# A change to a kernel

A Trainium2 kernel in Tile. Each change is traced through the code before it is run; then its result is given, and at the end why.

## The inputs

From the reference program:

~~~python
D_MODEL = 1024
BATCH = 1
SEQ = 512
DEPTH = 1
DEC_BATCH = 1
DEC_SEQ = 1024
PAST_LEN = 128
N_FOURIER_GROUPS = 4
FOURIER_GROUP_DIM = 128
FOURIER_WIDTH = N_FOURIER_GROUPS * FOURIER_GROUP_DIM
N_RET_HEADS = 8
RET_QK_DIM = 64
RET_V_DIM = 128
RET_QK_WIDTH = N_RET_HEADS * RET_QK_DIM
RET_V_WIDTH = N_RET_HEADS * RET_V_DIM
CHUNK = 128
ROPE_THETA = 10000.0
D_FF = 2816
CONV_WIDTH = 3
NORM_EPS = 1e-6
GN_EPS = 1e-5
IN_SPLITS = [FOURIER_WIDTH, RET_QK_WIDTH, RET_QK_WIDTH, RET_V_WIDTH, RET_V_WIDTH, D_MODEL, D_MODEL]
IN_WIDTH = sum(IN_SPLITS)
kernel_name = "hybrid_fnet_retention_convglu_encoder"
_drawn_inputs = setup_inputs
def setup_inputs(seed: int = 0) -> dict:
    key = jax.random.key(seed)
    ks = jax.random.split(key, 16)
    f32 = jnp.float32
    gamma0 = 1.0 - 2.0 ** (-5.0 - np.arange(N_RET_HEADS, dtype=np.float32))
    logit0 = jnp.asarray(np.log(gamma0 / (1.0 - gamma0)).astype(np.float32))
    decay_logit = logit0[None, None, :] + 0.05 * jax.random.normal(ks[7], (DEPTH, 2, N_RET_HEADS), f32)
    return {
        "x_prompt": jax.random.normal(ks[0], (BATCH, SEQ, D_MODEL), f32),
        "x_sample": jax.random.normal(ks[1], (DEC_BATCH, DEC_SEQ, D_MODEL), f32),
        "norm1_g": 1.0 + 0.02 * jax.random.normal(ks[2], (DEPTH, D_MODEL), f32),
        "w_in": jax.random.normal(ks[3], (DEPTH, D_MODEL, IN_WIDTH), f32) * D_MODEL ** -0.5,
        "w_four_proj": jax.random.normal(ks[4], (DEPTH, FOURIER_WIDTH, D_MODEL), f32) * FOURIER_WIDTH ** -0.5,
        "w_ret_proj": jax.random.normal(ks[5], (DEPTH, RET_V_WIDTH, D_MODEL), f32) * RET_V_WIDTH ** -0.5,
        "w_out": jax.random.normal(ks[6], (DEPTH, D_MODEL, D_MODEL), f32) * D_MODEL ** -0.5,
        "ret_decay_logit": decay_logit,
        "norm2_g": 1.0 + 0.02 * jax.random.normal(ks[8], (DEPTH, D_MODEL), f32),
        "w_up": jax.random.normal(ks[9], (DEPTH, D_MODEL, 2 * D_FF), f32) * D_MODEL ** -0.5,
        "conv_w": jax.random.normal(ks[10], (DEPTH, CONV_WIDTH, D_FF), f32) * CONV_WIDTH ** -0.5,
        "conv_b": 0.01 * jax.random.normal(ks[11], (DEPTH, D_FF), f32),
        "w_down": jax.random.normal(ks[12], (DEPTH, D_FF, D_MODEL), f32) * D_FF ** -0.5,
        "final_norm_g": 1.0 + 0.02 * jax.random.normal(ks[13], (D_MODEL,), f32),
    }
def setup_inputs(seed=0):
    import zlib
    import numpy as np
    out = dict(_drawn_inputs(seed))
    spreads = {}
    factors = {'norm1_g': 3.409, 'norm2_g': 4.077, 'conv_b': 23.395, 'final_norm_g': 7.509}
    for name, (base, spread) in spreads.items():
        noise = np.random.default_rng([zlib.crc32(name.encode()), seed]).standard_normal(out[name].shape)
        drawn = base * np.exp(spread * noise) if base else spread * noise
        out[name] = __import__('jax').numpy.asarray(drawn.astype(out[name].dtype))
    for name, factor in factors.items():
        out[name] = (out[name] * factor).astype(out[name].dtype)
    return out
~~~

## The kernel

This version passes the check below.

~~~python
from contextlib import ExitStack
import numpy as np
import concourse.bass as bass
from concourse import mybir
F32 = mybir.dt.float32
F32R = mybir.dt.float32r
AF = mybir.ActivationFunctionType
ALU = mybir.AluOpType
PSUM = bass.MemoryType.PSUM
DRAM = bass.MemoryType.DRAM
P = 128
KD = 8
TC = 512
FF = 22
HEADS = 8
EPS = 1e-6
GN_EPS = 1e-5
LOG2E = 1.4426950408889634
SEQS = ((0, 4, 0, 1), (4, 8, 1, 2))
SL_F, SL_GA, SL_GRET, SL_QKV, SL_GB = 0, 4, 12, 20, 36
SL_RP, SL_WO, SL_UP, SL_DN = 44, 52, 60, 104
N_SLABS = 126
FAST = {0: (), 2: (1, 3, 5, 7), 3: (0, 2, 3, 5, 6)}
C_ID, C_CS, C_POS, C_SEL, C_END = 0, 128, 256, 260, 388
R_A1, R_A2, R_COS, R_SIN, R_END = 0, 128, 256, 512, 1024
V_G1, V_G2, V_GF, V_CW, V_CB, V_DL, V_END = 0, 8, 16, 24, 90, 112, 128
def emit(ctx, tc, x, wsl, wfour, tab, cst, rcst, vec, out):
    nc = tc.nc
    const = ctx.enter_context(tc.tile_pool(name="const", bufs=1))
    dram = ctx.enter_context(tc.tile_pool(name="spill", bufs=1, space=DRAM))
    upool = ctx.enter_context(tc.tile_pool(name="u", bufs=24))
    psp = ctx.enter_context(tc.tile_pool(name="ps", bufs=8, space=PSUM))
    def bank(cols=512):
        t = psp.tile([P, 512], F32, name="bank", tag="bank")
        return t if cols == 512 else t[:, :cols]
    cs = const.tile([P, C_END], F32, name="cs")
    vc = const.tile([P, V_END], F32, name="vc")
    ones = const.tile([P, 1], F32, name="ones")
    nc.gpsimd.memset(ones, 1.0)
    warm = const.tile([P, 1], F32, name="warm")
    nc.scalar.activation(warm, ones, AF.Identity)
    mhalf = const.tile([P, 8], F32, name="mhalf")
    nc.gpsimd.memset(mhalf, -0.5)
    two = const.tile([P, 1], F32, name="two")
    nc.gpsimd.memset(two, 2.0)
    ident = cs[:, C_ID:C_ID + P]
    nc.sync.dma_start(vc, vec)
    def spill(name):
        return dram.tile([P, TC], F32, name=name, tag=name)
    ma_d = [[spill(f"ma{n}_{t}") for t in range(3)] for n in range(KD)]
    sb_d = [[spill(f"sb{n}_{t}") for t in range(3)] for n in range(KD)]
    og_d = [[spill(f"og{n}_{t}") for t in range(3)] for n in range(KD)]
    x2_d = [[spill(f"xx{n}_{t}") for t in range(3)] for n in range(KD)]
    def utile(kind, dtype=F32R):
        return upool.tile([P, TC], dtype, name=kind, tag=kind)
    def split(h, l, src):
        nc.scalar.copy(h, src)
        nc.vector.tensor_tensor(l, src, h.bitcast(F32), op=ALU.subtract)
    state = {}
    def tmp(name):
        pool, tag, bufs = state["tmp"]
        return pool.tile([P, TC], F32, name=name, tag=tag, bufs=bufs)
    def wtiles():
        r = wpool.tile([P, 1152], F32, name="wr", tag="wr", bufs=2)
        state["turn"] += 1
        pool, n = (state["wx"], 1) if state["wx"] and state["turn"] % 5 == 4 or state["turn"] < 0 else (wpool, 4)
        return (r, *(pool.tile([P, 1032], F32R, name=x, tag=x, bufs=n) for x in ("wl", "wh")))
    def slab(src, cols=1024):
        r, l, h = wtiles()
        nc.sync.dma_start(r[:, :cols], src)
        split(h[:, :cols], l[:, :cols], r[:, :cols])
        return h, l
    def slab_piece(src, k, r, hl):
        if r is None:
            r, *lh = wtiles()
            hl = lh[::-1]
        c = slice(k * 256, (k + 1) * 256)
        nc.sync.dma_start(r[:, c], src[:, c])
        split(hl[0][:, c], hl[1][:, c], r[:, c])
        return r, hl
    def wslab(i):
        return slab(wsl[i])
    def mm3(o, lh, ll, rh, rl, first, last):
        nc.tensor.matmul(o, lh, rh, start=first, stop=False)
        nc.tensor.matmul(o, ll, rh, start=False, stop=False)
        nc.tensor.matmul(o, lh, rl, start=False, stop=last)
    def proj_steps(ps, w, act):
        for k in range(KD):
            c = slice(k * P, (k + 1) * P)
            mm3(ps, w[0][:, c], w[1][:, c], act[0][k], act[1][k], k == 0, k == KD - 1)
            if k in (2, 5):
                yield
    def proj(w, act):
        ps = bank()
        for _ in proj_steps(ps, w, act):
            pass
        return ps
    def rstd_cols(acc, n=4):
        ps = bank(n)
        for c in range(n):
            nc.tensor.matmul(ps[:, c:c + 1], acc[:, c * P:(c + 1) * P], ones, start=True, stop=True)
        v = const.tile([P, 4], F32, name="nv", tag="nv", bufs=1)[:, :n]
        r = const.tile([P, 4], F32, name="nr", tag="nr", bufs=9)[:, :n]
        nc.vector.tensor_scalar(v, ps, 1.0 / 1024.0, EPS, op0=ALU.mult, op1=ALU.add)
        nc.gpsimd.tensor_tensor(r, v, mhalf[:, 0:n], op=ALU.pow)
        return r
    def rstd_rows(r, n=4):
        ps = bank()
        for c in range(n):
            nc.tensor.matmul(ps[:, c * P:(c + 1) * P], r[:, c:c + 1].broadcast_to([P, P]), ident,
                             start=True, stop=True)
        return ps
    class SumSq:
        def __init__(self, first=None, pool=False):
            self.acc, self.first, self.pool = None, first, pool
        def add(self, src, pool=False):
            sq = (self.first if self.acc is None and self.first is not None else tmp("sq"))[:, :src.shape[1]]
            if self.pool or pool:
                nc.gpsimd.tensor_tensor(sq, src, src, op=ALU.mult)
            else:
                nc.scalar.activation(sq, src, AF.Square)
            if self.acc is None:
                self.acc = sq
            else:
                (nc.gpsimd if self.pool else nc.vector).tensor_tensor(self.acc, self.acc, sq, op=ALU.add)
    wpool = ctx.enter_context(tc.tile_pool(name="w", bufs=4, reuse_waits="tile"))
    bctx = ExitStack()
    rc = bctx.enter_context(tc.tile_pool(name="rc", bufs=1, reuse_waits="tile"))
    state.update(wx=bctx.enter_context(tc.tile_pool(name="wx", bufs=1, reuse_waits="tile")), turn=-1)
    fctx = ExitStack()
    pqp = fctx.enter_context(tc.tile_pool(name="pq", bufs=1, side="right", reuse_waits="tile"))
    f1ctx = ExitStack()
    fp = f1ctx.enter_context(tc.tile_pool(name="f1", bufs=13, side="right", reuse_waits="tile"))
    state["tmp"] = fp, "f2", 13
    u = [None] * 3
    rcol, rrow = [None] * 3, [None] * 3
    class Prep:
        def __init__(self, t):
            self.t = t
            self.ss = SumSq(rc.tile([P, R_END], F32, name="rs", tag="rs")[:, :TC] if t == 0 else None, t == 2)
            self.xs = []
            u[t] = ([], [])
        def fetch(self):
            k = len(self.xs)
            if self.t == 1:
                xs = tmp("xs")
            else:
                xs = pqp.tile([P, 516], F32, name="xs", tag=f"pq1{k // 4}{k // 2 % 2}{'hl'[k % 2]}")[:, :TC]
            nc.sync.dma_start(xs, x[self.t, len(self.xs)])
            self.xs.append(xs)
        def scale(self):
            k = len(u[self.t][0])
            xs = self.xs[k]
            g = vc[:, V_G1 + k:V_G1 + k + 1]
            h, l = utile("uh"), utile("ul")
            nc.scalar.activation(h, xs, AF.Identity, scale=g)
            nc.vector.scalar_tensor_tensor(l, xs, g, h.bitcast(F32), op0=ALU.mult, op1=ALU.subtract)
            u[self.t][0].append(h)
            u[self.t][1].append(l)
        def square(self, k):
            self.ss.add(self.xs[k], self.t == 1 and k % 2 == 1)
            self.xs[k] = None
        def cols(self):
            rcol[self.t] = rstd_cols(self.ss.acc)
        def rows(self):
            ps = rstd_rows(rcol[self.t])
            rrow[self.t] = rc.tile([P, TC], F32, name=f"rrow{self.t}")
            nc.scalar.copy(rrow[self.t], ps)
    def f_slab(pr, kk):
        return wslab(SL_F + 2 * pr + kk)
    def f_mm(ps, g, t, k):
        c = slice((k % 4) * 256 + g % 2 * P, (k % 4) * 256 + (g % 2 + 1) * P)
        w = wf[g // 2][k // 4]
        mm3(ps, w[0][:, c], w[1][:, c], u[t][0][k], u[t][1][k], k == 0, k == KD - 1)
    ft = {}
    def f_evac(t, g, ps):
        ft[t, g] = fp.tile([P, TC], F32, name="ft", tag="f2")
        nc.scalar.copy(ft[t, g], ps)
    def f_proj(t, g):
        ps = bank()
        for k in range(KD):
            f_mm(ps, g, t, k)
        f_evac(t, g, ps)
    pq = {}
    z64 = [[fp.tile([P, n, 4], F32R, name=f"z64{i}{n}", bufs=1) for i in range(2)] for _, n, _, _ in SEQS]
    def channel_dft(si, pr):
        c0, ncs, t0, nt = SEQS[si]
        zt = []
        for c2 in range(ncs // 2):
            ps = bank()
            zh = fp.tile([P, 512], F32R, name="zh", tag="f2")
            zl = fp.tile([P, 512], F32R, name="zl", tag="f2")
            for j in range(2):
                c = 2 * c2 + j
                b = slice(j * 256, (j + 1) * 256)
                o = ps[:, b].rearrange("p (q g j) -> p q g j", q=2, g=2)
                for gi in range(2):
                    src = ft[t0 + c // 4, 2 * pr + gi]
                    nc.tensor.matmul(o[:, :, gi], src[:, (c % 4) * P:(c % 4 + 1) * P],
                                     cs[:, C_CS:C_CS + P], start=True, stop=True)
                r = rcol[t0 + c // 4][:, c % 4:c % 4 + 1]
                nc.scalar.activation(zh[:, b], ps[:, b], AF.Identity, scale=r)
                nc.vector.scalar_tensor_tensor(zl[:, b], ps[:, b], r, zh.bitcast(F32)[:, b],
                                               op0=ALU.mult, op1=ALU.subtract)
            for z, zz in ((zh, z64[si][0]), (zl, z64[si][1])):
                nc.vector.tensor_copy(zz[:, 2 * c2:2 * c2 + 2, 2 * pr:2 * pr + 2],
                                      z.bitcast(F32).rearrange("p (c q x) -> p c q x", c=2, q=2)[:, :, 1, 0:128:64])
            zt.append((zh, zl))
        return zt
    def sequence_dft(si, zts):
        c0, ncs, t0, nt = SEQS[si]
        spans = nt
        acc = {pr: [[bank(258) for _ in range(spans)] for _ in range(2)] for pr in zts}
        acc64 = [bank(258) for _ in range(spans)] if 1 in zts else []
        per = 4 // (2 * spans)
        for c in range(ncs):
            if c % per == 0:
                th, tl = slab(tab[si * 2 + c // per], 1032)
            b = (c % 2) * 256
            for pr, zt in zts.items():
                zh, zl = zt[c // 2]
                for q in range(2):
                    for s in range(spans):
                        col = ((c % per) * 2 * spans + q * spans + s) * 258
                        m = slice(b + q * P, b + (q + 1) * P)
                        args = (th[:, col:col + 258], tl[:, col:col + 258], c == 0, c == ncs - 1)
                        mm3(acc[pr][q][s], zh[:, m], zl[:, m], *args)
                        if q == 0 and pr == 1:
                            mm3(acc64[s][0:4], z64[si][0][:, c], z64[si][1][:, c], *args)
            yield
        w = spans * 258
        for pr in zts:
            for q in range(2):
                h, l = (pqp.tile([P, w], F32R, name=f"pq{x}", tag=f"pq{si}{pr}{q}{x}") for x in "hl")
                for s in range(spans):
                    m = slice(s * 258, (s + 1) * 258)
                    split(h[:, m], l[:, m], acc[pr][q][s])
                pq[si, pr, q] = h, l
        if not acc64:
            return
        m64 = fp.tile([P, 516], F32, name="m64", tag="m64", bufs=1)
        n64 = pqp.tile([P, w], F32R, name=f"n64{si}")
        for s in range(spans):
            nc.scalar.copy(m64[0:4, s * 258:(s + 1) * 258], acc64[s][0:4])
        for s in range(spans):
            m = slice(s * 258, (s + 1) * 258)
            ps = bank(258)
            nc.tensor.matmul(ps, cs[0:4, C_SEL:C_SEL + P], m64[0:4, m], start=True, stop=True)
            nc.scalar.copy(n64[:, m], ps)
            nc.vector.tensor_tensor(n64[32:64, m], ps[32:64], n64.bitcast(F32)[32:64, m], op=ALU.subtract)
        pq[si, 64] = n64
    def gate(pool, tag, ps, t, bufs=None):
        sg = pool.tile([P, TC], F32, name="sg", tag=tag, bufs=bufs)
        nc.vector.tensor_tensor(sg, ps, rrow[t], op=ALU.mult)
        nc.scalar.activation(sg, sg, AF.Sigmoid)
        return sg
    def gb_main(ns, pool, tag, bufs=None):
        for n in ns:
            wgb = wslab(SL_GB + n)
            for t in range(3):
                ps = bank()
                for _ in proj_steps(ps, wgb, u[t]):
                    yield
                sg = gate(pool, tag, ps, t, bufs)
                nc.scalar.dma_start(sb_d[n][t], sg)
                yield
    preps = [Prep(t) for t in range(3)]
    wf = [[None] * 2 for _ in range(2)]
    raw = [None] * 2
    for k in range(4):
        preps[0].fetch()
        for pr in range(2):
            raw[pr], wf[pr][0] = slab_piece(wsl[SL_F + 2 * pr], k, raw[pr], wf[pr][0])
        preps[0].scale()
    for kk in range(4):
        preps[0].fetch()
    for pr in range(2):
        wf[pr][1] = f_slab(pr, 1)
    state["turn"] = -N_SLABS
    for k in range(4):
        preps[0].scale()
    for k in range(KD):
        preps[1].fetch()
    nc.sync.dma_start(cs, cst)
    for k in range(KD):
        preps[0].square(k)
    fps = [bank() for _ in range(4)]
    for k in range(KD):
        for g in range(4):
            f_mm(fps[g], g, 0, k)
    preps[0].cols()
    for g in range(4):
        f_evac(0, g, fps[g])
    for k in range(KD):
        preps[1].scale()
        preps[1].square(k)
    def small(name, cols=16):
        return rc.tile([P, cols], F32, name=name)
    dl = vc[:, V_DL:V_DL + 16]
    a = const.tile([P, 16], F32, name="nv", tag="nv", bufs=1)
    e, z, z2, pl = (fp.tile([P, 16], F32, name=n, bufs=1) for n in ("de", "dz", "dz2", "dp"))
    nc.vector.scalar_tensor_tensor(a, dl, -1.0, dl, op0=ALU.mult, op1=ALU.max)
    nc.vector.tensor_scalar(a, a, -LOG2E, None, op0=ALU.mult)
    nc.gpsimd.tensor_tensor(e, two.broadcast_to([P, 16]), a, op=ALU.pow)
    for k in range(KD):
        preps[2].fetch()
    f_proj(1, 0)
    z00 = channel_dft(0, 0)
    f_proj(1, 1)
    z01 = channel_dft(0, 1)
    preps[1].cols()
    for k in range(KD):
        preps[2].scale()
    for i, _ in enumerate(sequence_dft(0, {0: z00, 1: z01})):
        preps[2].square(2 * i)
        preps[2].square(2 * i + 1)
    f_proj(2, 0)
    nc.vector.tensor_scalar(z, e, 2.0, None, op0=ALU.add)
    nc.vector.reciprocal(z2, z)
    nc.vector.tensor_tensor(z, e, z2, op=ALU.mult)
    nc.vector.tensor_tensor(z2, z, z, op=ALU.mult)
    nc.vector.tensor_scalar(pl, z2, 2.0 / 19.0, None, op0=ALU.mult)
    for m in (17, 15, 13, 11, 9, 7, 5, 3):
        nc.vector.scalar_tensor_tensor(pl, pl, 2.0 / m, z2, op0=ALU.add, op1=ALU.mult)
    nc.vector.scalar_tensor_tensor(pl, pl, 2.0, z, op0=ALU.add, op1=ALU.mult)
    nc.vector.tensor_scalar(z, dl, 0.0, None, op0=ALU.min)
    nc.vector.tensor_tensor(z, z, pl, op=ALU.subtract)
    f_proj(2, 1)
    preps[2].cols()
    l2 = const.tile([P, 16], F32, name="nv", tag="nv", bufs=1)
    nc.vector.tensor_scalar(l2, z, LOG2E, None, op0=ALU.mult)
    ex = rc.tile([P, 2, 2, 8], F32, name="ex")
    for which in range(2):
        for d in range(2):
            col = C_POS + 2 * which + d
            nc.vector.tensor_scalar(ex[:, which, d], l2[:, 8 * d:8 * d + 8], cs[:, col:col + 1],
                                    0.0 if which else -3.0, op0=ALU.mult, op1=ALU.add)
    qk_dec = rc.tile([P, 2, 2, 8], F32, name="qk_dec")
    gx = small("gx", 8)
    nc.vector.tensor_scalar(gx[0:64], l2[0:64, 0:8], 128.0, None, op0=ALU.mult)
    nc.vector.tensor_scalar(gx[64:128], l2[64:128, 8:16], 128.0, None, op0=ALU.mult)
    g128 = small("g128", 8)
    nc.gpsimd.tensor_tensor(g128, two.broadcast_to([P, 8]), gx, op=ALU.pow)
    nc.gpsimd.tensor_tensor(qk_dec.rearrange("p a b c -> p (a b c)"), two.broadcast_to([P, 32]),
                            ex.rearrange("p a b c -> p (a b c)"), op=ALU.pow)
    rs = rc.tile([P, R_END], F32, name="rs", tag="rs")
    nc.sync.dma_start(rs, rcst)
    decD, decT = {}, {}
    def decay_d(hp):
        D = rc.tile([P, 2, P], F32, name="D", tag="D", bufs=4)
        for i in range(2):
            h = 2 * hp + i
            nc.vector.tensor_scalar(D[:, i], rs[:, R_A1:R_A1 + P], l2[:, h:h + 1], None, op0=ALU.mult)
            nc.vector.scalar_tensor_tensor(D[:, i], rs[:, R_A2:R_A2 + P], l2[:, 8 + h:9 + h], D[:, i],
                                           op0=ALU.mult, op1=ALU.add)
        D = D.rearrange("p h n -> p (h n)")
        decD[hp] = D
        for q in range(4):
            m = slice(64 * q, 64 * (q + 1))
            nc.gpsimd.tensor_tensor(D[:, m], two.broadcast_to([P, 64]), D[:, m], op=ALU.pow)
    def decay_t(hp):
        TD = rc.tile([P, 2, P], F32, name="TD", tag="TD", bufs=2)
        ps = bank(256)
        for i in range(2):
            h = 2 * hp + i
            nc.vector.tensor_copy(TD[:, i].rearrange("p (d j) -> p d j", d=2),
                                  qk_dec[:, 0, :, h].unsqueeze(2).broadcast_to([P, 2, 64]))
            nc.tensor.transpose(ps[:, i * P:(i + 1) * P], TD[:, i], ident)
        decT[hp] = TD.rearrange("p h n -> p (h n)")
        nc.vector.tensor_copy(decT[hp], ps)
    z10 = channel_dft(1, 0)
    for hp in range(4):
        decay_d(hp)
    todo = [(t, g) for g in (2, 3) for t in (1, 2)]
    for i, _ in enumerate(sequence_dft(1, {0: z10})):
        if i % 2 == 0 and todo:
            f_proj(*todo.pop(0))
    state["turn"] = -1
    for q in preps:
        q.rows()
    z11 = channel_dft(1, 1)
    fill = gb_main(range(1), fp, "f2", 13)
    next(fill)
    for _ in sequence_dft(1, {1: z11}):
        next(fill, None)
    list(fill)
    f1ctx.close()
    f2ctx = ExitStack()
    f2 = f2ctx.enter_context(tc.tile_pool(name="f2", bufs=2, side="right", reuse_waits="tile"))
    for n in range(KD):
        ra, wl, wh = wtiles()
        rb = ra[:, 640:1152]
        nc.sync.dma_start(ra, wfour[n])
        nc.vector.tensor_tensor(ra[:, 0:256], ra[:, 0:256], rb[:, 0:256], op=ALU.add)
        nc.vector.tensor_tensor(ra[:, 256:512], ra[:, 256:512], rb[:, 256:512], op=ALU.subtract)
        split(wh[:, :640], wl[:, :640], ra[:, :640])
        nc.vector.tensor_copy(wh[64:96, 512:640], wl[64:96, 512:640])
        br = f2.tile([P, 3 * TC], F32, name="br", tag="br")
        for si, (c0, ncs, t0, nt) in enumerate(SEQS):
            S = nt * TC
            b = br[:, t0 * TC:t0 * TC + S]
            for s in range(nt):
                m = slice(s * 258, (s + 1) * 258)
                pe, po = bank(258), bank(258)
                for q, ps in ((0, pe), (1, po)):
                    for pr in range(2):
                        c = slice((2 * q + pr) * P, (2 * q + pr + 1) * P)
                        h, l = pq[si, pr, q]
                        mm3(ps, wh[:, c], wl[:, c], h[:, m], l[:, m], pr == 0, q == 1 and pr == 1)
                    if q == 0:
                        nc.tensor.matmul(ps, wh[:, 512:640], pq[si, 64][:, m], start=False, stop=True)
                ob = f2.tile([P, 258], F32, name="ob", tag="ob")
                nc.scalar.copy(ob, po)
                lo = s * 258
                hi = min(lo + 258, S // 2 + 1)
                nc.vector.tensor_tensor(b[:, lo:hi], pe[:, :hi - lo], ob[:, :hi - lo], op=ALU.add)
                rl, rh = max(lo, 1), min(hi, S // 2)
                nc.vector.tensor_tensor(b[:, S - rl:S - rh:-1], pe[:, rl - lo:rh - lo], ob[:, rl - lo:rh - lo],
                                        op=ALU.subtract)
        wga = wslab(SL_GA + n)
        for t in range(3):
            sg = gate(f2, "sga", proj(wga, u[t]), t)
            nc.vector.tensor_tensor(sg, sg, br[:, t * TC:(t + 1) * TC], op=ALU.mult)
            nc.sync.dma_start(ma_d[n][t], sg)
    f2ctx.close()
    fctx.close()
    sides = []
    def drive(main):
        for _ in main:
            for sd in list(sides):
                if next(sd, sides) is sides:
                    sides.remove(sd)
    rctx = ExitStack()
    rp = rctx.enter_context(tc.tile_pool(name="ret", bufs=2, side="right", reuse_waits="tile"))
    qbds = []
    for i in range(2):
        qbd = rp.tile([P, 2, P], F32, name=f"qbd{i}", tag=f"qbd{i}", bufs=1)
        nc.gpsimd.memset(qbd, 0.0)
        qbds.append(qbd)
    turn = [0]
    class Seq:
        def __init__(self, hp, si):
            self.hp, self.si = hp, si
            self.S, self.qd, self.os = {}, {}, {}
            self.st = None
        def s_tile(self, c):
            if c not in self.S:
                self.S[c] = rp.tile([P, 256], F32, name="S", tag="S", bufs=8)
            return self.S[c]
    def ret_chunk(sq, c, ps):
        hp = sq.hp
        c0, ncs, t0, nt = SEQS[sq.si]
        S = sq.S
        pr = rp.tile([P, 512], F32, name="pr", tag="pr")
        nc.scalar.activation(pr, ps, AF.Identity, scale=rcol[t0 + c // 4][:, c % 4:c % 4 + 1])
        v = pr[:, 256:512]
        t1 = rp.tile([P, 4, 2, 32], F32, name="t1", tag="t1")
        t2 = rp.tile([P, 4, 2, 32], F32, name="t2", tag="t2", bufs=1)
        cos = rs[:, R_COS + 32 * c:R_COS + 32 * (c + 1)]
        sin = rs[:, R_SIN + 64 * c:R_SIN + 64 * (c + 1)].rearrange("p (s j) -> p s j", s=2)
        nc.vector.tensor_tensor(t1.rearrange("p a s j -> p (a s) j"),
                                pr[:, 0:256].rearrange("p (a j) -> p a j", j=32),
                                cos.unsqueeze(1).broadcast_to([P, 8, 32]), op=ALU.mult)
        nc.vector.tensor_tensor(t2, pr[:, 0:256].rearrange("p (a s j) -> p a s j", s=2, j=32)[:, :, ::-1, :],
                                sin.unsqueeze(1).broadcast_to([P, 4, 2, 32]), op=ALU.mult)
        r = rp.tile([P, 384], F32, name="r", tag="r")
        t1f, t2f = (q.rearrange("p a s j -> p a (s j)") for q in (t1, t2))
        nc.vector.tensor_tensor(r[:, 0:256].rearrange("p (h d j) -> p h d j", h=2, d=2),
                                t1f[:, 0:2].unsqueeze(2).broadcast_to([P, 2, 2, 64]),
                                t2f[:, 0:2].unsqueeze(2).broadcast_to([P, 2, 2, 64]), op=ALU.add)
        rk = r[:, 256:384].rearrange("p (h j) -> p h j", h=2)
        nc.vector.tensor_tensor(rk, t1f[:, 2:4], t2f[:, 2:4], op=ALU.add)
        kd = rp.tile([P, 2, 2, 64], F32, name="kd", tag="kd")
        nc.gpsimd.tensor_tensor(kd, rk.unsqueeze(2).broadcast_to([P, 2, 2, 64]),
                                qk_dec[:, 1, :, 2 * hp:2 * hp + 2].rearrange("p d h -> p h d")
                                .unsqueeze(3).broadcast_to([P, 2, 2, 64]), op=ALU.mult)
        yield
        yield
        tp = bank(384)
        for i in (2, 0, 1):
            nc.tensor.transpose(tp[:, i * P:(i + 1) * P], r[:, i * P:(i + 1) * P], ident)
        kT = rp.tile([P, P], F32, name="kT", tag="kT")
        nc.scalar.copy(kT, tp[:, 256:384])
        qbd = qbds[turn[0] % 2]
        turn[0] += 1
        nc.scalar.copy(qbd[0:64, 0], tp[0:64, 0:P])
        nc.vector.tensor_copy(qbd[64:128, 1], tp[64:128, P:2 * P])
        qd = sq.qd[c] = rp.tile([P, 256], F32, name="qd", tag="qd", bufs=9)
        nc.vector.tensor_tensor(qd, tp[:, 0:256], decT[hp], op=ALU.mult)
        yield
        sp = bank(256)
        nc.tensor.matmul(sp, kT, qbd.rearrange("p h n -> p (h n)"), start=True, stop=True)
        sT = rp.tile([P, 256], F32, name="sT", tag="sT")
        nc.vector.scalar_tensor_tensor(sT, sp, 0.125, decD[hp], op0=ALU.mult, op1=ALU.mult)
        yield
        kvp = bank()
        for i in range(2):
            m = slice(i * P, (i + 1) * P)
            nc.tensor.matmul(kvp[:, 256 + i * P:256 + (i + 1) * P], kd[:, i].rearrange("p d j -> p (d j)"),
                             v[:, m], start=True, stop=True)
        for i in range(2):
            m = slice(i * P, (i + 1) * P)
            nc.tensor.matmul(kvp[:, m], sT[:, m], v[:, m], start=True, stop=True)
        if c == 0:
            nc.gpsimd.memset(sq.s_tile(0)[0:64], 0.0)
        if c + 1 < ncs:
            nxt = sq.s_tile(c + 1)
            if c == 0:
                nc.scalar.copy(nxt[0:64], kvp[0:64, 256:512])
            else:
                for i in range(2):
                    m = slice(i * P, (i + 1) * P)
                    nc.vector.scalar_tensor_tensor(nxt[0:64, m], S[c][0:64, m],
                                                   g128[0:64, 2 * hp + i:2 * hp + i + 1],
                                                   kvp[0:64, 256 + i * P:256 + (i + 1) * P],
                                                   op0=ALU.mult, op1=ALU.add)
        else:
            nc.gpsimd.memset(S[c][64:128], 0.0)
        if c > 0:
            nc.scalar.copy(S[c - 1][64:128], kvp[64:128, 256:512])
        sq.os[c] = rp.tile([P, 256], F32, name="o", tag="o", bufs=12)
        nc.scalar.copy(sq.os[c], kvp[:, 0:256])
        if c == ncs - 1:
            sides.append(ret_states(sq))
    def ret_states(sq):
        hp = sq.hp
        c0, ncs, t0, nt = SEQS[sq.si]
        S, qd, os = sq.S, sq.qd, sq.os
        for c in range(ncs - 2, 0, -1):
            for i in range(2):
                m = slice(i * P, (i + 1) * P)
                nc.vector.scalar_tensor_tensor(S[c - 1][64:128, m], S[c][64:128, m],
                                               g128[64:128, 2 * hp + i:2 * hp + i + 1],
                                               S[c - 1][64:128, m], op0=ALU.mult, op1=ALU.add)
        yield
        for q in range(nt):
            st = rp.tile([P, 4, 2, 6], F32, name="st", tag="st")
            mv = rp.tile([P, 4, 2, 2], F32, name="mv", tag="mv")
            rr = rp.tile([P, 8], F32, name="rr", tag="rr")
            for j in range(3, -1, -1) if q == 0 and nt == 1 else range(4):
                c = 4 * q + j
                ps = bank(256)
                for i in range(2):
                    m = slice(i * P, (i + 1) * P)
                    nc.tensor.matmul(ps[:, m], qd[c][:, m], S[c][:, m], start=True, stop=True)
                nc.vector.tensor_tensor(os[c], ps, os[c], op=ALU.add)
                for i in range(2):
                    nc.vector.bn_stats(st[:, j, i], os[c][:, i * P:(i + 1) * P])
                    nc.vector.bn_aggr(mv[:, j, i], st[:, j, i])
                yield
            nc.vector.tensor_scalar(rr, mv.rearrange("p j i s -> p (j i) s")[:, :, 1], GN_EPS, None, op0=ALU.add)
            nc.gpsimd.tensor_tensor(rr, rr, mhalf, op=ALU.pow)
            yield
            yield
            for j in range(4):
                c = 4 * q + j
                for i in range(2):
                    m = slice(i * P, (i + 1) * P)
                    nc.vector.tensor_scalar(os[c][:, m], os[c][:, m], mv[:, j, i, 0:1],
                                            rr[:, 2 * j + i:2 * j + i + 1], op0=ALU.subtract, op1=ALU.mult)
            yield
    def ret_store(sq, q, i, sg):
        t = SEQS[sq.si][2] + q
        ps = bank()
        for j in range(4):
            nc.tensor.transpose(ps[:, j * P:(j + 1) * P], sq.os[4 * q + j][:, i * P:(i + 1) * P], ident)
        nc.vector.tensor_tensor(sg, ps, sg, op=ALU.mult)
        nc.sync.dma_start(og_d[2 * sq.hp + i][t], sg)
    def ret_stores(todo):
        for args in todo:
            ret_store(*args)
            yield
    def ret_main():
        for hp in range(4):
            wq = [wslab(SL_QKV + 4 * hp + i) for i in range(4)]
            seqs = []
            for si in range(2):
                c0, ncs, t0, nt = SEQS[si]
                sq = Seq(hp, si)
                seqs.append(sq)
                for c in range(ncs):
                    t = t0 + c // 4
                    tok = slice((c % 4) * P, (c % 4 + 1) * P)
                    ps = bank()
                    for k in range(KD):
                        col = slice((k % 2) * 512, (k % 2 + 1) * 512)
                        wh, wl = (w[:, col] for w in wq[k // 2])
                        mm3(ps, u[t][0][k][:, tok], u[t][1][k][:, tok], wh, wl, k == 0, k == KD - 1)
                        if k in (2, 5):
                            yield
                    sides.append(ret_chunk(sq, c, ps))
                    yield
            wg = [wslab(SL_GRET + 2 * hp + i) for i in range(2)]
            todo = []
            for t in range(3):
                for i in range(2):
                    ps = bank()
                    for _ in proj_steps(ps, wg[i], u[t]):
                        yield
                    g = rp.tile([P, TC], F32, name="g", tag="g")
                    sg = rp.tile([P, TC], F32, name="sg", tag="sg", bufs=4)
                    nc.vector.tensor_tensor(g, ps, rrow[t], op=ALU.mult)
                    nc.scalar.activation(sg, g, AF.Sigmoid)
                    nc.gpsimd.tensor_tensor(sg, g, sg, op=ALU.mult)
                    todo.append((seqs[0], 0, i, sg) if t == 0 else (seqs[1], t - 1, i, sg))
                    yield
                if t == 0 and hp < 3:
                    decay_t(hp + 1)
                if t == 0:
                    sides.append(ret_stores(todo))
                    todo = []
            sides.append(ret_stores(todo))
    decay_t(0)
    drive(ret_main())
    drive(gb_main(range(1, 5), rp, "g"))
    while sides:
        drive([0])
    rctx.close()
    cctx = ExitStack()
    cp = cctx.enter_context(tc.tile_pool(name="mrg", bufs=5, side="right", reuse_waits="tile"))
    def og_split(t):
        gh, gl = [], []
        for k in range(KD):
            o = cp.tile([P, TC], F32, name="og", tag="st")
            l = cp.tile([P, TC], F32R, name="gl", tag="gl", bufs=KD)
            h = cp.tile([P, TC], F32R, name="gh", tag="gh", bufs=KD)
            nc.sync.dma_start(o, og_d[k][t])
            split(h, l, o)
            gh.append(h)
            gl.append(l)
        return gh, gl
    drive(gb_main(range(5, 6), cp, "st"))
    og = og_split(0)
    drive(gb_main(range(6, 8), cp, "st"))
    bctx.close()
    state["wx"] = None
    ntp = ctx.enter_context(tc.tile_pool(name="nt", bufs=4, reuse_waits="tile"))
    state["tmp"] = ntp, "nt", 4
    mp = cctx.enter_context(tc.tile_pool(name="mh", bufs=KD, side="right", reuse_waits="tile"))
    u2 = [None] * 3
    def norm2(t, xs, ss):
        r = rstd_cols(ss.acc)
        yield
        ps = rstd_rows(r)
        u2[t] = ([], [])
        for k in range(KD):
            s = tmp("xn")
            nc.vector.scalar_tensor_tensor(s, xs[k], vc[:, V_G2 + k:V_G2 + k + 1], ps, op0=ALU.mult, op1=ALU.mult)
            xs[k] = None
            h, l = utile("uh"), utile("ul")
            u2[t][0].append(h)
            u2[t][1].append(l)
            split(h, l, s)
    pend = None
    for t in range(3):
        mh, ml = [], []
        for n in range(KD):
            w = wslab(SL_RP + n)
            ps = proj(w, og)
            l = mp.tile([P, TC], F32R, name="ml", tag="ml")
            h = mp.tile([P, TC], F32R, name="mh", tag="mh")
            sb = cp.tile([P, TC], F32, name="sb", tag="st")
            ma = cp.tile([P, TC], F32, name="ma", tag="st")
            nc.sync.dma_start(sb, sb_d[n][t])
            nc.sync.dma_start(ma, ma_d[n][t])
            nc.vector.tensor_tensor(sb, ps, sb, op=ALU.mult)
            nc.gpsimd.tensor_tensor(sb, sb, ma, op=ALU.add)
            split(h, l, sb)
            mh.append(h)
            ml.append(l)
            if pend:
                if next(pend, 0) == 0:
                    pend = None
        if t < 2:
            og = og_split(t + 1)
        ss = SumSq()
        xs = []
        for n in range(KD):
            w = wslab(SL_WO + n)
            ps = proj(w, (mh, ml))
            xr = utile("uh", F32)
            nc.sync.dma_start(xr, x[t, n])
            nc.vector.tensor_tensor(xr, ps, xr, op=ALU.add)
            nc.sync.dma_start(x2_d[n][t], xr)
            ss.add(xr)
            xs.append(xr)
        pend = norm2(t, xs, ss)
    groups = ((0,), (1, 2))
    ys = {}
    pool = {}
    def up(gi, j):
        dp = pool["d"]
        ts = groups[gi]
        n = len(ts) * TC
        w = wslab(SL_UP + 2 * j)
        hc = dp.tile([P, 2 * TC], F32, name="hc", tag="hc", bufs=2)
        cw = [vc[:, V_CW + 3 * j + i:V_CW + 3 * j + i + 1] for i in range(3)]
        hps = []
        for i, t in enumerate(ts):
            ps = proj(w, u2[t])
            nc.scalar.activation(hc[:, i * TC:(i + 1) * TC], ps, AF.Identity,
                                 bias=vc[:, V_CB + j:V_CB + j + 1], scale=cw[1])
            hps.append(ps)
        for i, ps in enumerate(hps):
            o = i * TC
            e = min(o + TC + 1, n)
            s = hc[:, o + 1:e]
            nc.vector.scalar_tensor_tensor(s, ps[:, :e - o - 1], cw[0], s, op0=ALU.mult, op1=ALU.add)
            b = max(o - 1, 0)
            s = hc[:, b:o + TC - 1]
            nc.vector.scalar_tensor_tensor(s, ps[:, b + 1 - o:TC], cw[2], s, op0=ALU.mult, op1=ALU.add)
        nc.scalar.activation(hc[:, :n], hc[:, :n], AF.Gelu)
        w = wslab(SL_UP + 2 * j + 1)
        al = dp.tile([P, 2 * TC], F32R, name="al", tag="al", bufs=3)
        ah = dp.tile([P, 2 * TC], F32R, name="ah", tag="ah", bufs=3)
        for i, t in enumerate(ts):
            ps = proj(w, u2[t])
            m = slice(i * TC, (i + 1) * TC)
            nc.vector.tensor_tensor(hc[:, m], ps, hc[:, m], op=ALU.mult)
        split(ah[:, :n], al[:, :n], hc[:, :n])
        return ah, al
    def final(t, m, ss, fast):
        cols = m.stop - m.start
        for _ in range(3):
            yield
        r = rstd_cols(ss.acc, cols // P)
        for _ in range(4):
            yield
        ps = rstd_rows(r, cols // P)
        rr = pool["d"].tile([P, 2 * TC], F32, name="hc", tag="hc", bufs=2)[:, :cols]
        nc.scalar.copy(rr, ps[:, :cols])
        for n in range(KD):
            y = ys[t, n][:, m]
            if n in fast:
                nc.vector.tensor_tensor(y, y, ps[:, :cols], op=ALU.mult)
            else:
                nc.gpsimd.tensor_tensor(y, y, rr, op=ALU.mult)
            nc.sync.dma_start(out[t, n, :, m], y)
            yield
    late = []
    def tick():
        for it in list(late):
            if next(it, late) is late:
                late.remove(it)
    def down(gi, b, acts):
        dp = pool["d"]
        ts = groups[gi]
        ws = [wslab(SL_DN + 2 * b + i) for i in range(2)]
        last = b == FF // 2 - 1
        units = [(i * TC, t, slice(0, TC)) for i, t in enumerate(ts)]
        if last and gi:
            o, t, _ = units.pop()
            units += [(o, t, slice(0, TC // 2)), (o + TC // 2, t, slice(TC // 2, TC))]
        for o, t, tm in units:
            cols = tm.stop - tm.start
            m = slice(o, o + cols)
            ss = SumSq()
            for n in range(KD):
                c = slice(n * P, (n + 1) * P)
                ps = bank(cols)
                for q in range(2):
                    mm3(ps, ws[q][0][:, c], ws[q][1][:, c], acts[q][0][:, m], acts[q][1][:, m], q == 0, q == 1)
                if b == 0:
                    ys[t, n] = dp.tile([P, TC], F32, name="y", tag="y", bufs=16)
                y = ys[t, n][:, tm]
                if b == 0:
                    x2 = tmp("x2")
                    nc.sync.dma_start(x2, x2_d[n][t])
                    nc.vector.tensor_tensor(y, ps, x2, op=ALU.add)
                else:
                    nc.vector.tensor_tensor(y, ps, y, op=ALU.add)
                if last:
                    ss.add(y)
                    nc.scalar.activation(y, y, AF.Identity, scale=vc[:, V_GF + n:V_GF + n + 1])
                if n % 2 or last:
                    tick()
            if last:
                late.append(final(t, tm, ss, FAST[o // 256] if gi else ()))
    todo = None
    for gi in range(2):
        for b in range(FF // 2):
            if gi == 0 and b == 0:
                late.append(pend)
                w0 = None
                cctx.close()
                pool["d"] = ctx.enter_context(tc.tile_pool(name="ffn", bufs=5, side="right", reuse_waits="tile"))
            acts = [up(gi, 2 * b)]
            tick()
            if todo:
                down(*todo)
            acts.append(up(gi, 2 * b + 1))
            todo = (gi, b, acts)
    down(*todo)
    while late:
        tick()
def _layout(inputs):
    f = lambda a: np.ascontiguousarray(a, dtype=np.float32)
    xs = np.concatenate([np.asarray(inputs["x_prompt"])[0], np.asarray(inputs["x_sample"])[0]], axis=0)
    x = f(xs.reshape(3, TC, KD, P).transpose(0, 2, 3, 1))
    def cols(w, n):
        return w[:, n * P:(n + 1) * P].reshape(KD, P, P).transpose(1, 0, 2).reshape(P, 1024)
    w_in = np.asarray(inputs["w_in"])[0]
    w_up = np.asarray(inputs["w_up"])[0]
    w_dn = np.asarray(inputs["w_down"])[0]
    w_rp = np.asarray(inputs["w_ret_proj"])[0]
    w_o = np.asarray(inputs["w_out"])[0]
    w_f = np.asarray(inputs["w_four_proj"])[0]
    sl = []
    for pr in range(2):
        sl += list(w_in[:, pr * 256:(pr + 1) * 256].reshape(2, 4, P, 256).transpose(0, 2, 1, 3).reshape(2, P, 1024))
    sl += [cols(w_in[:, 3584:4608], n) for n in range(8)]
    sl += [cols(w_in[:, 2560:3584], n) for n in range(8)]
    for hp in range(4):
        g = np.concatenate([w_in[:, 512 + hp * 128:512 + (hp + 1) * 128],
                            w_in[:, 1024 + hp * 128:1024 + (hp + 1) * 128],
                            w_in[:, 1536 + hp * 256:1536 + (hp + 1) * 256]], axis=1)
        g = g.reshape(4, 2, P, 512).transpose(0, 2, 1, 3).reshape(4, P, 1024)
        sl += list(g)
    sl += [cols(w_in[:, 4608:5632], n) for n in range(8)]
    sl += [cols(w_rp, n) for n in range(8)]
    sl += [cols(w_o, n) for n in range(8)]
    for j in range(FF):
        sl += [cols(w_up, j), cols(w_up, FF + j)]
    sl += [w_dn[j * P:(j + 1) * P] for j in range(FF)]
    wsl = f(np.stack(sl))
    w3 = w_f.reshape(4, 128, 1024)
    z = np.zeros((1, 1024), np.float32)
    rows = np.zeros((P, 1152 // P, 1024), np.float32)
    for pr in range(2):
        for gi in range(2):
            w = w3[2 * pr + gi]
            m = slice(gi * 64, gi * 64 + 64)
            up_, dn_ = w[0:64], np.concatenate([z, w[127:64:-1]])
            rows[m, pr] = up_
            rows[m, 5 + pr] = dn_
            rows[m, 2 + pr] = dn_
            rows[m, 7 + pr] = np.concatenate([z, w[1:64]])
    for g in range(4):
        for r in (0, 32, 64):
            rows[r + g, 4] = w3[g, 64]
    wfour = f(rows.reshape(P, 9, KD, P).transpose(2, 0, 1, 3).reshape(KD, P, 1152))
    tab = []
    for S, spans in ((512, 1), (1024, 2)):
        s = np.arange(spans * 258, dtype=np.int64)
        t = np.arange(S, dtype=np.int64)
        ang = 2.0 * np.pi * ((t[:, None] * s[None, :]) % S) / S
        both = np.concatenate([np.cos(ang), np.sin(ang)], axis=1) / np.sqrt(S * 128.0)
        per = 2 // spans
        both = both.reshape(S // (P * per), per, P, spans * 516).transpose(0, 2, 1, 3)
        tab.append(both.reshape(-1, P, 1032))
    tab = f(np.concatenate(tab))
    cst = np.zeros((P, C_END), np.float32)
    cst[:, C_ID:C_ID + P] = np.eye(P)
    i = np.arange(P)
    ang = 2.0 * np.pi * ((i[:, None] * i[None, :]) % P) / P
    cst[:, C_CS:C_CS + 65] = np.cos(ang[:, 0:65])
    cst[:, C_CS + 65:C_CS + P] = np.sin(ang[:, 1:64])
    cst[:, C_POS:C_POS + 4] = np.stack([i + 1, 128 - i, 127 - i, i], axis=1)
    for g in range(4):
        for r in (0, 32, 64):
            cst[g, C_SEL + r + g] = 1.0
    rcst = np.zeros((P, R_END), np.float32)
    d = i[None, :] - i[:, None]
    rcst[:, R_A1:R_A1 + P] = np.maximum(d, 0)
    rcst[:, R_A2:R_A2 + P] = np.maximum(-d, 0)
    inv = (10000.0 ** (-np.arange(0, 64, 2, dtype=np.float32) / np.float32(64))).astype(np.float32)
    ang = (np.arange(1024, dtype=np.float32)[:, None] * inv[None, :]).astype(np.float32).astype(np.float64)
    ang = ang.reshape(8, P, 32).transpose(1, 0, 2)
    rcst[:, R_COS:R_COS + 256] = np.cos(ang).reshape(P, 256)
    rcst[:, R_SIN:R_SIN + 512] = np.stack([-np.sin(ang), np.sin(ang)], axis=2).reshape(P, 512)
    vec = np.zeros((P, V_END), np.float32)
    vec[:, V_G1:V_G1 + 8] = np.asarray(inputs["norm1_g"])[0].reshape(8, P).T
    vec[:, V_G2:V_G2 + 8] = np.asarray(inputs["norm2_g"])[0].reshape(8, P).T
    vec[:, V_GF:V_GF + 8] = np.asarray(inputs["final_norm_g"]).reshape(8, P).T
    vec[:, V_CW:V_CW + 66] = np.asarray(inputs["conv_w"])[0].reshape(3, FF, P).transpose(2, 1, 0).reshape(P, 66)
    vec[:, V_CB:V_CB + FF] = np.asarray(inputs["conv_b"])[0].reshape(FF, P).T
    vec[:, V_DL:V_DL + 16] = np.asarray(inputs["ret_decay_logit"])[0].reshape(1, 16)
    return [("x", x), ("wsl", wsl), ("wfour", wfour), ("tab", tab), ("cst", f(cst)), ("rcst", f(rcst)),
            ("vec", f(vec))]
def kernel(**inputs):
    import concourse.bacc as _bacc
    import concourse.tile as _tile
    from concourse.bass_utils import run_bass_kernel_spmd as _run
    arrays = _layout(inputs)
    nc = _bacc.Bacc("TRN2", target_bir_lowering=False, num_devices=1, dynamic_dma_scratch_size=1024)
    args = [nc.dram_tensor(n, a.shape, F32, kind="ExternalInput").ap() for n, a in arrays]
    out = nc.dram_tensor("out", (3, KD, P, TC), F32, kind="ExternalOutput").ap()
    with _tile.TileContext(nc) as tc, ExitStack() as ctx:
        emit(ctx, tc, *args, out)
    r = _run(nc, [dict(arrays)], core_ids=[0])
    y = np.asarray(r.results[0]["out"]).transpose(0, 3, 1, 2).reshape(3 * TC, 1024)
    return np.ascontiguousarray(y[None, :TC]), np.ascontiguousarray(y[None, TC:])
~~~

## The check

Each version is built for the chip and then run in the instruction-level simulator with its race detector on. The run must end, and the outputs must be finite and agree with the reference within bounds. A version can fail by a data race, a semaphore race, a deadlock, NaN or inf, wrong values, a read of memory that it has not written, or a refusal by the build. The simulator fills memory that was never written with NaN and refuses most reads of bytes that still belong to an earlier tile. Tile gives a tile its slot at its first write; tiles of one tag take their slots in the order in which the code first writes them, while other ready work may be reordered; a deadlock over slots is found when the kernel is built.

## Change 1, to the kernel above

~~~diff
--- before.py
+++ after.py
@@ -20,7 +20,7 @@
 SL_F, SL_GA, SL_GRET, SL_QKV, SL_GB = 0, 4, 12, 20, 36
 SL_RP, SL_WO, SL_UP, SL_DN = 44, 52, 60, 104
 N_SLABS = 126
-FAST = {0: (), 2: (1, 3, 5, 7), 3: (0, 2, 3, 5, 6)}
+FAST = {0: (1, 3, 5), 2: (1, 3, 5, 7), 3: (0, 2, 3, 5, 6)}
 C_ID, C_CS, C_POS, C_SEL, C_END = 0, 128, 256, 260, 388
 R_A1, R_A2, R_COS, R_SIN, R_END = 0, 128, 256, 512, 1024
 V_G1, V_G2, V_GF, V_CW, V_CB, V_DL, V_END = 0, 8, 16, 24, 90, 112, 128
@@ -721,7 +721,7 @@
         return ah, al
     def final(t, m, ss, fast):
         cols = m.stop - m.start
-        for _ in range(3):
+        for _ in range(4):
             yield
         r = rstd_cols(ss.acc, cols // P)
         for _ in range(4):
~~~

### Trace

1. Hunk 1 changes `FAST[0]` from `()` to `(1, 3, 5)`. This picks the engine and operand of the final multiply, so it touches a `bank` tile's lifetime, tag `hc` and the `y` tiles. Hunk 2 changes the leading yields of `final` from 3 to 4, which moves `rstd_cols`, `rstd_rows`, the `hc` tile `rr` and every `out` DMA one tick later. Tags involved: `bank` (8), `nt` (4), `y` (16), `hc` (2), `nv` (1), `nr` (9).

2. Who uses `FAST[0]`? The call is `FAST[o // 256] if gi else ()`. Group 0 still gets `()`. In group 1 the last block's units have o = 0, 512, 768, giving keys 0, 2, 3. Key 0 is t=1 with 512 columns. Is the fast operand legal? `nc.vector.tensor_tensor(y, y, ps[:, :cols])` has one PSUM input and one SBUF input, and the Trainium skill allows VectorE one PSUM tensor input. Rows n = 1, 3, 5 read the same values that `rr` copies. Numerically closed.

3. Does the longer bank lifetime hurt at the end? Every n ticks in the last block. The t=1 final is appended, then unit 2 gives ticks 1-8 and unit 3 gives ticks 9-16. With 4 yields, cols falls on tick 5, rows on tick 9, and outputs n=0..7 on ticks 9..16. Its bank is held to tick 14, one of eight, while unit 3's adds go into existing `y` tiles and free their banks. Closed.

4. `hc` in that tail: `rr` of the three finals spans ticks 9-16, 17-23 and 25-32, against two slots. In `nt`, acc1 lives to tick 5 beside acc2, leaving two slots for squares. Both close.

5. Next is the group 0 final. `down(0, 10, ...)` runs at gi=1, b=0 and appends it after its loop. `up(1, 1)` has no tick. At b=1, `up(1, 2)` is followed by tick 1. Then `down(1, 0, ...)` runs with `last` false, and `if n % 2 or last: tick()` gives ticks 2, 3, 4, 5 after n = 1, 3, 5, 7 of t=1, and ticks 6, 7, 8, 9 after n = 1, 3, 5, 7 of t=2.

6. Before the change: ticks 1-3 yield, tick 4 emits cols, ticks 5-7 yield, and tick 8 emits rows and output n=0, after n=5 of t=2. After the change: ticks 1-4 yield, tick 5 emits cols, ticks 6-8 yield, and tick 9 emits rows, after n=7 of t=2.

7. What does t=2 need meanwhile? `ys[t, n] = dp.tile(... tag="y", bufs=16)` is taken when b == 0. Slots held: y[0,0..7], which still await the final's multiply and `out` DMA, and y[1,0..7], which live to the end of group 1. That is 16 of 16. So y[2,0], first written by `nc.vector.tensor_tensor(y, ps, x2, op=ALU.add)`, must wait until y[0,0] is released, and that needs the final's rows.

8. Can the final overtake the blocked add? Other ready work may be reordered, but `bank` tiles are first written in code order. Each t=2 `ps = bank(cols)` is read only by its blocked add, so it keeps its bank.
   Before: n=0..5 hold 6 banks and the rows tile is the seventh, so it fits. `nc.scalar.copy(rr, ps[:, :cols])` frees that bank, and y[0,0] goes out. Then n=0 drains; n=1..7 hold 7 until tick 9 frees y[0,1], leaving 6 held. `up(1, 3)` needs two at once through `hps`, for a total of 8. This fits exactly and agrees with the passing version.
   After: n=0..7 of t=2 hold 8 of 8 banks before `rstd_rows` calls `bank()` for the ninth.

9. Is there another way out? The cols bank at tick 5 precedes t=2 and frees after `tensor_scalar`. Does acc0 in `nt` block t=1? It holds one of four slots while `x2` rotates through the other three, so it does not. For t=2, `x2` tiles of n=0..3 wait with their adds, but that does not stop the matmuls for n=4..7, which need only weights and `acts`. Those matmuls must come before the rows tile's first write by the tag's order. No bank can be freed: t=2's first bank waits for the y[2,0] add, this waits for a `y` slot, the slot waits for y[0,0]'s multiply with `rr`, `rr` waits for the rows matmul, and that waits for a bank. The cycle is closed.

10. `rr` is not the blocker: `hc` from `up(1, 2)` ends at its split, so a slot is available. `nr` has nine buffers and `nv` is consumed promptly by POOL.

11. Ranking: hunk 1 is sound. Hunk 2 creates a slot cycle between `bank` and `y` that does not depend on timing, since it follows from tag order and counts (8 held of 8, 16 held of 16). The forecast is a deadlock found at build, in group 1's first `down`, before any value is computed.

Verdict before the run: it deadlocks (chance of passing: 4 in 100).

### Result

The version deadlocked.

~~~text
DeadlockException: Deadlock detected!
Tile y_13380 (needed by I-13383, InstTensorTensor from kernel.py::769) is waiting for a slot of tag 'y' (without tag= or offset=, a tile's tag is its name) of pool 'ffn' (bufs=16); all of that tag's slots are held by y_10646, y_10657, y_10668, y_10679, y_10690, y_10701, y_10712, y_10723, y_13283, y_13294, y_13305, y_13316, y_13327, y_13338, y_13349, y_13360.
Tile x2_13425 (needed by I-13426, InstDMACopy from kernel.py::768) is waiting for a slot of tag 'nt' of pool 'nt' (bufs=4); all of that tag's slots are held by x2_13381, x2_13392, x2_13403, x2_13414.
Tile bank_13461 (needed by I-13462, InstMatmult from kernel.py::110) is waiting for a slot of tag 'bank' (without tag= or offset=, a tile's tag is its name) of pool 'ps' (bufs=8); all of that tag's slots are held by bank_13373, bank_13384, bank_13395, bank_13406, bank_13417, bank_13428, bank_13439, bank_13450.
Tile wr_13876 (needed by I-13879, InstDMACopy from kernel.py::70) is waiting for a slot of tag 'wr' (without tag= or offset=, a tile's tag is its name) of pool 'w' (bufs=2); all of that tag's slots are held by wr_13724, wr_13730.
Tile wh_13726 (needed by I-13728, InstTensorCopy from kernel.py::57) is waiting for a slot of tag 'wh' (without tag= or offset=, a tile's tag is its name) of pool 'w' (bufs=4); all of that tag's slots are held by wh_13472, wh_13536, wh_13598, wh_13662.
If the tiles on a line above must be live at the same time, raise bufs= for their tag or give some of them another tag.
  line 888, in kernel: with _tile.TileContext(nc) as tc, ExitStack() as ctx:
~~~

## Trying a fix

Steps 8 and 9 found it: `y_13380` lacks a slot of 16, and eight banks, `bank_13373` to `bank_13450`, leave `bank_13461` none. The fourth leading yield moved the rows to tick 9. A repair must bring them back to tick 8, keeping the later cols.

~~~diff
--- before.py
+++ after.py
@@ -725,5 +725,5 @@
             yield
         r = rstd_cols(ss.acc, cols // P)
-        for _ in range(4):
+        for _ in range(3):
             yield
         ps = rstd_rows(r, cols // P)
~~~

Cols stay at tick 5 and rows return to tick 8, after n=5 of t=2, where six banks are held and rows take the seventh. The later drain keeps the passing version's counts. In the tail acc1 lives to tick 5, leaving two `nt` slots for squares; the t=1 rows bank lasts to tick 13; the `hc` spans at ticks 8-15, 16-22 and 24-31 do not overlap. Little new risk remains. Chance of passing: 95 in 100.

The patched version passed the check.

The pass confirms that cols at tick 5 and rows at tick 8 fit, with `FAST[0]` at `(1, 3, 5)`; the patched version was not run on a chip. The patch cures the fault. It gives up one yield between cols and rows, so the later rows, `rr` and `out` DMAs of the change are lost. "Must bring them back to tick 8" is too strong: any arrangement that breaks the cycle would do. Hunk 1 was not tested alone.

## Why change 1 failed

The check's text gives the deciding rule: tiles of one tag are first written in code order, so the rows matmul cannot take a bank ahead of t=2 tiles that the code requests earlier. Before the change, three leading yields put the rows after n=5, as the seventh of eight banks. Group 0's `y` slots could then be released while t=2 still waited for them.

On a chip. The build stops while the instructions are being ordered, so no program exists and nothing reaches a chip.

The trace in hindsight. The forecast was right. Step 8 decided it, with steps 5 to 7 supplying the tick schedule and the 16 of 16 `y` count. The result settles that ready work could not bypass the bank order. The passing version and the patched version both put rows on tick 8, and for the passing version step 8 counted that they fit there. The patched version also accepts cols on tick 5 and the larger `FAST[0]`, in line with steps 2 and 3.

To carry over. When a yield is added to a generator whose work frees slots that the driving loop is waiting for, list the ticks and count the tiles of a shared tag that the loop holds before each later first write of the generator in that tag. One yield here moved the first write of the rows tile from the seventh place to the ninth, with eight banks.
